# A change to a kernel

A Trainium2 kernel in Tile. Each change is traced through the code before it is run; then its result is given, and at the end why.

## The inputs

From the reference program:

~~~python
D_MODEL = 1024
BATCH = 1
SEQ = 512
DEPTH = 2
N_MIXERS = 2
N_MLA = (DEPTH + 1) // 2
N_GLA = DEPTH // 2
MLA_HEADS = 8
QK_NOPE = 128
QK_ROPE = 64
V_HEAD = 128
Q_LORA = 384
KV_LORA = 256
ROPE_THETA = 10000.0
Q_BLOCK = 128
GLA_HEADS = 4
GLA_DK = D_MODEL // 2
GLA_DV = D_MODEL
GLA_HEAD_K = GLA_DK // GLA_HEADS
GLA_HEAD_V = GLA_DV // GLA_HEADS
GATE_RANK = 16
GATE_NORMALIZER = 16.0
CHUNK = 64
D_FF = 4 * D_MODEL
EPS = 1e-6
kernel_name = "hybrid_mla_gla_sqrelu_trunk"
_drawn_inputs = setup_inputs
def setup_inputs(seed: int = 0) -> dict:
    key = jax.random.key(seed)
    ks = jax.random.split(key, 20)
    def w(k, n, fan_in, fan_out):
        return jax.random.normal(k, (n, fan_in, fan_out), jnp.float32) * (fan_in ** -0.5)
    def gain(k, shape):
        return 1.0 + 0.01 * jax.random.normal(k, shape, jnp.float32)
    x = jax.random.normal(ks[0], (BATCH, SEQ, D_MODEL), jnp.float32)
    positions = jnp.broadcast_to(jnp.arange(SEQ, dtype=jnp.int32), (BATCH, SEQ))
    gla_in_width = 2 * GLA_DK + 2 * GLA_DV + GATE_RANK
    return {
        "x": x,
        "positions": positions,
        "norm_mix": gain(ks[1], (DEPTH, D_MODEL)),
        "norm_mlp": gain(ks[2], (DEPTH, D_MODEL)),
        "mla_w_in": w(ks[3], N_MLA, D_MODEL, Q_LORA + KV_LORA + QK_ROPE),
        "mla_q_norm": gain(ks[4], (N_MLA, Q_LORA)),
        "mla_w_uq": w(ks[5], N_MLA, Q_LORA, MLA_HEADS * (QK_NOPE + QK_ROPE)),
        "mla_kv_norm": gain(ks[6], (N_MLA, KV_LORA)),
        "mla_w_ukv": w(ks[7], N_MLA, KV_LORA, MLA_HEADS * (QK_NOPE + V_HEAD)),
        "mla_w_o": w(ks[8], N_MLA, MLA_HEADS * V_HEAD, D_MODEL),
        "gla_w_in": w(ks[9], N_GLA, D_MODEL, gla_in_width),
        "gla_w_gk_up": w(ks[10], N_GLA, GATE_RANK, GLA_DK),
        "gla_b_gk": 0.1 * jax.random.normal(ks[11], (N_GLA, GLA_DK), jnp.float32),
        "gla_g_norm": gain(ks[12], (N_GLA, GLA_HEAD_V)),
        "gla_w_o": w(ks[13], N_GLA, GLA_DV, D_MODEL),
        "mlp_w_up": w(ks[14], DEPTH, D_MODEL, D_FF),
        "mlp_w_down": w(ks[15], DEPTH, D_FF, D_MODEL),
        "final_norm": gain(ks[16], (D_MODEL,)),
    }
def setup_inputs(seed=0):
    import zlib
    import numpy as np
    out = dict(_drawn_inputs(seed))
    spreads = {}
    factors = {'norm_mix': 6.273,
     'norm_mlp': 4.299,
     'mla_q_norm': 8.0,
     'mla_kv_norm': 8.0,
     'gla_b_gk': 2.922,
     'gla_g_norm': 8.0,
     'final_norm': 5.697}
    for name, (base, spread) in spreads.items():
        noise = np.random.default_rng([zlib.crc32(name.encode()), seed]).standard_normal(out[name].shape)
        drawn = base * np.exp(spread * noise) if base else spread * noise
        out[name] = __import__('jax').numpy.asarray(drawn.astype(out[name].dtype))
    for name, factor in factors.items():
        out[name] = (out[name] * factor).astype(out[name].dtype)
    return out
~~~

## The kernel

This version passes the check below. Parts that the changes do not touch are left out, as marked.

~~~python
from contextlib import ExitStack, nullcontext
from fractions import Fraction
import numpy as np
import concourse.bass as bass
import concourse.tile as tile
from concourse import mybir
from concourse._compat import with_exitstack
from concourse.masks import make_identity
F32 = mybir.dt.float32
F32R = mybir.dt.float32r
BF16 = mybir.dt.bfloat16
I32 = mybir.dt.int32
AF = mybir.ActivationFunctionType
ALU = mybir.AluOpType
AX = mybir.AxisListType
P = 128
D = 1024
S = 512
NT = S // P
ND = D // P
FF = 4096
FB = 512
TH = S // 2
MH = 8
NOPE = 128
ROPE = 64
VD = 128
QL = 384
KL = 256
GH = 4
DK = 512
HV = 256
RANK = 16
EPS = 1e-6
PACE = 1.27
Q_PART = 0.75
SCALE = (Q_PART / (NOPE + ROPE)) ** 0.5
GSCALE = 1.0 / 16.0
NEG = -1.0e30
MAGIC = 12582912.0
GAINS = ["norm_mix", "norm_mlp", "mla_q_norm", "mla_kv_norm", "gla_b_gk", "final_norm", "gla_g_norm"]
GAIN_COL = {"mix": 0, "mlp": 16, "qn": 32, "kvn": 35, "bgk": 37, "fin": 41, "gn": 49}
N_GAIN = 51
@with_exitstack
def trunk_kernel(ctx: ExitStack, tc: tile.TileContext, t_in: dict, out: bass.AP, out_row: bass.AP):
    nc = tc.nc
    PE, ACT, DVE, POOL, SP = nc.tensor, nc.scalar, nc.vector, nc.gpsimd, nc.sync
    const = ctx.enter_context(tc.tile_pool(name="const", bufs=1))
    sb = ctx.enter_context(tc.tile_pool(name="sb", bufs=1))
    count = [0]
    def uname(s):
        count[0] += 1
        return f"{s}_{count[0]}"
    BANKS = {False: {"a": 2, "b": 3, "c": 3}, True: {"b": 3, "c": 1}}
    psum = {}
    def psum_layout(paired):
        if psum:
            psum["es"].close()
        es = psum["es"] = ExitStack()
        psum["pool"] = es.enter_context(
            tc.tile_pool(name=uname("psum"), bufs=1, space=bass.MemoryType.PSUM, reuse_waits="tile")
        )
        psum["banks"] = BANKS[paired]
    def bank(tag):
        return psum["pool"].tile([P, 512], F32, tag=f"ps_{tag}", bufs=psum["banks"][tag], name=uname("ps"))
    def two_banks(tag):
        return psum["pool"].tile([P, 1024], F32, tag=f"ps_{tag}", bufs=1, name=uname("ps2"))
    def split_banks(tag):
        t = two_banks(tag)
        return [t[:, :512], t[:, 512:]]
    ctx.callback(lambda: psum["es"].close())
    psum_layout(False)
    def tmp(shape=(P, 512), dt=F32):
        return sb.tile(list(shape), dt, tag="tmp", bufs=6, name=uname("tmp"))
    def slot(tag, shape=(P, 512)):
        return sb.tile(list(shape), F32R, tag=f"set_{tag}", bufs=16, name=uname("set"))
    def both_parts():
        return sb.tile([P, 2, S], F32R, tag="set_A", bufs=8, name=uname("set"))
    def f(ap):
        return ap.bitcast(F32)
    def split(src, hi, lo, hi_eng=ACT, lo_eng=DVE, order=lambda i: i):
        if hi_eng is ACT:
            order(ACT.activation(hi, src, AF.Copy))
        else:
            hi_eng.tensor_copy(hi, src)
        lo_eng.tensor_tensor(lo, src, f(hi), ALU.subtract)
    def mm3(psum, w, x, start, stop):
        wh, wl = w
        xh, xl = x
        PE.matmul(psum, wh, xh, start=start, stop=False)
        PE.matmul(psum, wh, xl, start=False, stop=False)
        PE.matmul(psum, wl, xh, start=False, stop=stop)
    table = [None]
    def exp_set():
        table[0] = tc.keep_in_program_order(ACT.preload_act_table_set("natural_log_exp_and_others"))
    def act_e(*a, **k):
        with tc.issue_after(table[0].ins):
            return ACT.activation(*a, **k)
    ident = const.tile([P, P], F32, name="ident")
    make_identity(nc, ident)
    def tr(psum, src):
        PE.transpose(psum, src, ident[: src.shape[0], : src.shape[0]])
    def load(src, a, n):
        raw = sb.tile([P, a, n], F32, tag="wraw", bufs=2, name=uname("wraw"))
        SP.dma_start(raw, src)
        return raw
    def piece(raw, a, n, order=lambda i: i):
        hi = sb.tile([P, a, n], F32R, tag="wh", bufs=3, name=uname("wh"))
        lo = sb.tile([P, a, n], F32R, tag="wl", bufs=3, name=uname("wl"))
        split(raw, hi, lo, order=order)
        return hi, lo
    def cut(pair, *idx):
        return tuple(t[idx] for t in pair)
    rope_es = ExitStack()
    rk = rope_es.enter_context(tc.tile_pool(name="rope_keep", bufs=1, reuse_waits="tile"))
    gains = const.tile([P, N_GAIN + NT + 32], F32, name="gains")
    pos_i = gains[:, N_GAIN : N_GAIN + NT].bitcast(I32)
    invf = gains[:, N_GAIN + NT :]
    xall = const.tile([P, ND, S], F32, name="xT")
    xT = [xall[:, j] for j in range(ND)]
    x_in = t_in["x"].rearrange("(j p) t -> p j t", p=P)
    def load_x(q, j):
        q.dma_start(xall[:, j], x_in[:, j])
    eps_t = const.tile([P, 1], F32, name="eps_t")
    DVE.memset(eps_t, EPS)
    one_t = const.tile([P, 1], F32, name="one_t")
    DVE.memset(one_t, 1.0)
    ones_r = const.tile([P, P], F32R, name="ones128")
    ones128 = f(ones_r)
    DVE.memset(ones128, 1.0)
    ident_b = rk.tile([P, P], BF16, name="ident_b")
    DVE.tensor_copy(ident_b, ident)
    causal = rk.tile([P, P], BF16, name="causal")
    DVE.memset(causal, 0.0)
    POOL.affine_select(causal, causal, [[-1, P]], ALU.is_ge, NEG, base=0, channel_multiplier=1)
    def inv_tile(n, pool):
        t = pool.tile([P, P], F32R, name=f"inv{n}")
        DVE.memset(f(t), 1.0 / n)
        return t
    inv_dr = inv_tile(D, const)
    inv_d = f(inv_dr)
    RB = 32
    row_eps = rk.tile([3 * RB, 1], F32, name="row_eps")
    row_mix = rk.tile([3 * RB, 1], F32, name="row_mix")
# ... lines 145 to 147 left out
    def row_weights(name, r, v):
        t = rk.tile([P, 3 * RB], F32R, name=name)
        DVE.memset(f(t), 0.0)
        DVE.memset(f(t)[:, r * RB : (r + 1) * RB], v)
        return t
    mean_kv = row_weights("mean_kv", 0, 1.0 / KL)
    mean_q = row_weights("mean_q", 1, Q_PART / QL)
    def gcol(name, j):
        c = GAIN_COL[name] + j
        return gains[:, c : c + 1]
    def rsqrt(r, m, n, eps=eps_t):
        rows = r.shape[0]
        l = tmp((rows, n))
        act_e(l, m, AF.Ln, bias=eps)
        y0 = tmp((rows, n))
        act_e(y0, l, AF.Exp, scale=-0.5)
        a = tmp((rows, n))
        DVE.scalar_tensor_tensor(a, m, EPS if eps is eps_t else eps, y0, ALU.add, ALU.mult)
        b = tmp((rows, n))
        DVE.scalar_tensor_tensor(b, a, -0.5, y0, ALU.mult, ALU.mult)
        DVE.scalar_tensor_tensor(r, b, 1.5, y0, ALU.add, ALU.mult)
    def parts_of(acc, room):
        parts = room(), room()
        split(acc, *parts)
        return parts
    class Norm:
        def __init__(self, n_tiles, inv, gname, g0):
            self.n, self.inv, self.g, self.g0 = n_tiles, inv, gname, g0
            self.acc = None
            self.out = [None] * n_tiles
            self.parts = [None] * n_tiles
            self.copies = [None] * n_tiles
            self.seen = 0
            self.room = lambda: tmp(dt=F32R)
        def square(self, src):
            if self.seen == 0:
                self.acc = sb.tile([P, S], F32, tag="acc", bufs=2, name=uname("acc"))
                i = ACT.activation(self.acc, src, AF.Square)
            else:
                s = tmp()
                i = ACT.activation(s, src, AF.Square)
                DVE.tensor_tensor(self.acc, self.acc, s, ALU.add)
            self.seen += 1
            if self.seen == self.n:
                self.close()
            return i
        def scaled(self, j, src, order=lambda i: i):
            parts = self.parts[j] = both_parts()
            hi, lo = parts[:, 0], parts[:, 1]
            g = gcol(self.g, self.g0 + j)
            self.copies[j] = order(ACT.activation(hi, src, AF.Copy, scale=g))
            DVE.scalar_tensor_tensor(lo, src, g, f(hi), ALU.mult, ALU.subtract)
            self.out[j] = (hi, lo)
        def add(self, j, src):
            self.scaled(j, src)
            self.square(src)
        def close(self):
            self.sums = parts_of(self.acc, self.room)
        def finish(self):
            m = bank("c")
            for i in range(2):
                PE.matmul(m, self.inv, self.sums[i], start=i == 0, stop=i == 1)
            r = sb.tile([P, S], F32, tag="rstd", bufs=2, name=uname("rstd"))
            rsqrt(r, m, S)
            self.rstd = r
            return r
    def sm(n):
        return sb.tile([P, n], F32, tag="sm", bufs=10, name=uname("sm"))
    def small_rstd(ms, n, scale):
# ... lines 217 to 226 left out
        r = sb.tile([P, n], F32, tag="srstd", bufs=4, name=uname("srstd"))
# ... lines 228 to 231 left out
    def rope_turns():
        sh = (P, NT, 32)
        es = ExitStack()
        rp = es.enter_context(tc.tile_pool(name="rope", bufs=1, reuse_waits="tile"))
        def tmp(shape, dt=F32):
            return rp.tile(list(shape), dt, tag="rope", bufs=8, name=uname("rope"))
# ... lines 238 to 249 left out
        for _ in range(4):
            e = 0
            while frac * 2**e < 2048:
                e += 1
            c.append(Fraction(int(frac * 2**e), 2**e))
            frac -= c[-1]
        c = [float(v) for v in c]
        def wrap(t):
            m = part
            POOL.tensor_scalar(m, t, 1.0, MAGIC, ALU.mult, ALU.add)
            POOL.tensor_scalar(m, m, 1.0, -MAGIC, ALU.mult, ALU.add)
            POOL.tensor_tensor(t, t, m, ALU.subtract)
# ... lines 262 to 271 left out
        r = rk.tile([P, 2, NT, 32], F32, name="rope_turns")
# ... lines 273 to 279 left out
    def rope_tables(r, rx):
        tabs = rk.tile([P, 2, NT, 32], F32, name="rope_tabs")
        tc.keep_in_program_order(ACT.activation(tabs, r, AF.Sin, scale=2.0 * float(np.pi)))
        exp_set()
        tabs_q = rk.tile([P, 2, NT, 32], F32, name="rope_tabs_q")
        DVE.tensor_scalar(tabs_q, tabs, SCALE, None, ALU.mult)
        DVE.tensor_tensor(tabs, tabs, rx.unsqueeze(1).unsqueeze(3).to_broadcast([P, 2, NT, 32]), ALU.mult)
        return tabs[:, 0], tabs[:, 1], tabs_q[:, 0], tabs_q[:, 1]
    def a_type(psum, w, x, start=True, stop=True, cols=slice(None)):
        nk = len(x)
        for k in range(nk):
            mm3(psum, cut(w, slice(None), k, cols), x[k], start and k == 0, stop and k == nk - 1)
    def a_pair(psums, w, nrm):
        for k in range(ND):
            if k == 5:
                nrm.finish()
            for j in range(2):
                mm3(psums[j], cut(w[j], slice(None), k), nrm.out[k], k == 0, k == ND - 1)
    def col_chunk(w2d, c0, n):
        return load(w2d[:, c0 : c0 + n].rearrange("(k p) n -> p k n", p=P), w2d.shape[0] // P, n)
    def mla(layer, nrm, first, pools):
# ... lines 301 to 303 left out
        X = nrm.out
        (es, keep), (pre, pp) = pools
        def latent(psum, g, hi, lo, acc):
            ACT.activation(hi, psum, AF.Copy, scale=g)
            sq = tmp() if acc else f(slot("B"))
            ACT.activation(sq, psum, AF.Square)
            DVE.scalar_tensor_tensor(lo, psum, g, f(hi), ALU.mult, ALU.subtract)
            if acc:
                DVE.tensor_tensor(acc[0], acc[0], sq, ALU.add)
            else:
                acc.append(sq)
            return hi, lo
        kv_sq, q_sq = [], []
        CKV, CVL, CQ = [], [], []
        def latent_q(psum):
            j = len(CQ)
            hi, lo = (keep.tile([P, S], F32R, tag=f"cq{j}{x}", name=f"cq{j}{x}") for x in "hl")
            CQ.append(latent(psum, gcol("qn", 3 * layer + j), hi, lo, q_sq))
# ... lines 322 to 328 left out
        KH = ND // 2
        raw = sb.tile([P, ND, 256], F32, tag="wraw", bufs=2, name=uname("wraw"))
# ... lines 331 to 354 left out
        wr = sb.tile([P, ND, 2, ROPE], F32R, tag="wh", bufs=3, name="w_kr")
# ... lines 356 to 362 left out
        kr = pp.tile([P, S], F32, tag="kr", name="kr")
# ... lines 364 to 375 left out
        rows = sb.tile([3 * RB, S], F32, tag="rstd", bufs=2, name=uname("rstd"))
        rsqrt(rows, means, S, row_eps)
        raw = sb.tile([P, 2, MH, VD], F32, tag="wraw", bufs=2, name="wraw_v")
# ... lines 379 to 381 left out
        V = [[None, None] for _ in range(NT)]
        VP = []
        def evac_v(t, hf, p):
            r = cols[:, t, 0:1]
            if t == NT - 1:
                V[t][hf] = f(both_parts()[:, 0])
                ACT.activation(V[t][hf], p, AF.Copy, scale=r)
                return
            parts = both_parts()
            hi, lo = parts[:, 0], parts[:, 1]
            ACT.activation(hi, p, AF.Copy, scale=r)
            DVE.scalar_tensor_tensor(lo, p, r, f(hi), ALU.mult, ALU.subtract)
            V[t][hf] = (hi, lo)
        for t in range(NT):
            tk = slice(t * P, (t + 1) * P)
            for hf in range(2):
# ... lines 398 to 400 left out
                if (t, hf) == (1, 1):
# ... lines 402 to 404 left out
                    cols = keep.tile([P, NT, 3], F32, tag="cols", name="cols")
# ... lines 406 to 409 left out
                elif t < 2:
                    VP.append((t, hf, p))
                else:
                    evac_v(t, hf, p)
            if t == 1:
                r_kv = sb.tile([P, S], F32, tag="rstd", bufs=2, name=uname("rstd"))
                for i in range(P // RB):
                    SP.dma_start(r_kv[i * RB : (i + 1) * RB], rows[:RB])
                for j in range(2):
                    y = tmp()
                    DVE.scalar_tensor_tensor(y, pkv[j], gcol("kvn", 2 * layer + j), r_kv, ALU.mult, ALU.mult)
                    hi, lo = (keep.tile([P, S], F32R, tag=f"ckv{j}{x}", name=f"ckv{j}{x}") for x in "hl")
# ... lines 422 to 432 left out
        raw = sb.tile([P, 3, MH, ROPE], F32, tag="wraw", bufs=2, name="wraw_qr")
# ... lines 434 to 449 left out
        def project(h, tag="a"):
            if h % 4 == 0:
                raw = sb.tile([P, 3, 4, NOPE], F32, tag="wraw", bufs=2, name=uname("wraw_qn"))
# ... lines 453 to 455 left out
                raw = sb.tile([P, 2, 4, NOPE], F32, tag="wraw", bufs=2, name=uname("wraw_kn"))
# ... lines 457 to 465 left out
            for name, w, c, X_ in (("q", wn["p"], (h % 2) * P, CQ), ("k", wk["p"], (h % 4) * P, CKV)):
                p = bank(tag)
                a_type(p, w, X_, cols=slice(c, c + P))
                c0 = P if name == "q" else 0
                full = keep.tile([P, P], F32, tag=name + "f", bufs=2, name=uname(name + "f"))
                hi, lo = (keep.tile([P, S - c0], F32R, tag=name + x, bufs=2, name=uname(name + x)) for x in "hl")
                if name == "q":
                    ACT.activation(hi, p[:, c0:], AF.Copy, scale=SCALE)
                    ACT.activation(full, p[:, :P], AF.Copy, scale=SCALE)
                    DVE.scalar_tensor_tensor(lo, p[:, c0:], SCALE, f(hi), ALU.mult, ALU.subtract)
                else:
                    ACT.activation(hi, p, AF.Copy)
                    ACT.activation(full, p[:, :P], AF.Copy)
# ... lines 479 to 484 left out
        def afterwards():
            return tc.issue_after(started[0]) if started else nullcontext()
        H = ROPE // 2
        cos, sin, cos_q, sin_q = tables
        def rotate(dst, src, c, s, shape, eng=DVE):
            ma, mb = tmp(shape), tmp(shape)
            DVE.tensor_tensor(ma, src, c, ALU.mult)
            eng.tensor_tensor(mb, src, s, ALU.mult)
            DVE.tensor_tensor(dst[:, :, 0], ma[:, :, 0], mb[:, :, 1], ALU.subtract)
            DVE.tensor_tensor(dst[:, :, 1], ma[:, :, 1], mb[:, :, 0], ALU.add)
# ... lines 495 to 506 left out
        KA = keep.tile([P, S], F32R, tag="KA", name="KA")
        KB = keep.tile([P, S], F32R, tag="KB", name="KB")
# ... lines 509 to 513 left out
        HH = MH // 2
        QR = [f(slot("B", (P, 2, HH, 2, H))) for _ in range(NT)]
        QST = {}
        def rotate_q(t, g):
            rotate(
                QR[t][:, g],
                qs[t].rearrange("p (g h a c) -> p g h a c", g=2, h=HH, a=2)[:, g],
                cos_q[:, t].unsqueeze(1).unsqueeze(1).to_broadcast([P, HH, 2, H]),
                sin_q[:, t].unsqueeze(1).unsqueeze(1).to_broadcast([P, HH, 2, H]),
                (P, HH, 2, H),
                POOL if g else DVE,
            )
        def turn_q(h):
            p = bank("c")
            for t in range(NT):
                tr(p[:, t * P : (t + 1) * P], QR[t][:, h // HH, h % HH : h % HH + 2].rearrange("p h a c -> p (h a c)"))
            for r in range(2):
                own, other = slice(r * ROPE, (r + 1) * ROPE), slice((1 - r) * ROPE, (2 - r) * ROPE)
                y = QST[h + r] = slot("B")
                ACT.activation(y[own], p[own], AF.Copy)
                DVE.tensor_tensor(y[other], p[own], f(y[own]), ALU.subtract)
# ... lines 535 to 539 left out
        ap = aes.enter_context(tc.tile_pool(name="mla_attn", bufs=1, reuse_waits="tile"))
        def scores(h, q, k):
# ... lines 542 to 544 left out
            for i in (0, 2, 1, 3):
# ... lines 546 to 548 left out
                if i == 0:
                    PE.matmul(o, q[2], k[2], start=True, stop=False)
                else:
                    qk = slice(tk.start - P, tk.stop - P)
                    PE.matmul(o, q[0][:, qk], k[0][:, :n], start=True, stop=False)
                    PE.matmul(o, q[0][:, qk], k[1][:, :n], start=False, stop=False)
                    PE.matmul(o, q[1][:, qk], k[0][:, :n], start=False, stop=False)
                PE.matmul(o, QST[h][:, tk], KA[:, :n], start=False, stop=False)
                PE.matmul(o, QST[h][:, tk], KB[:, :n], start=False, stop=True)
            stats = [sb.tile([P, 4], F32, tag="stat", bufs=8, name=uname("stat")) for _ in range(NT)]
            def mask(o, m):
                DVE.tensor_tensor(o, o, m, ALU.add)
            def top(i):
                st = stats[i]
                DVE.reduce_max(st[:, 0:1], outs[i], AX.X, negate=True)
                DVE.tensor_tensor(st[:, 3:4], st[:, 0:1], cols[:, i, 1:2], ALU.mult)
            mask(both.rearrange("p (a c) -> p a c", a=4)[:, 0:4:3], causal.unsqueeze(1).to_broadcast([P, 2, P]))
# ... lines 566 to 571 left out
            for i in (0, 2, 1, 3):
                st = stats[i]
                e = ap.tile([P, (i + 1) * P], F32, tag=f"pr{i}", bufs=1, name=uname("pr"))
# ... lines 575 to 581 left out
        O = [None] * MH
        def turn(probs):
            PT = []
            for js in ((0,), (1,), (2, 3)):
                p = bank("c")
                c, cols = 0, []
                for j in js:
                    cols.append(slice(c, c + S - j * P))
                    for i in range(j, NT):
                        tr(p[:, c : c + P], probs[i][:, j * P : (j + 1) * P])
                        c += P
                last = cols.pop() if js[-1] == NT - 1 else None
                n = cols[-1].stop
                hi = ap.tile([P, n], F32R, tag=f"PTh{js[0]}", bufs=1, name=uname("PTh"))
                lo = ap.tile([P, n], F32R, tag=f"PTl{js[0]}", bufs=1, name=uname("PTl"))
# ... lines 597 to 599 left out
                if last:
                    full = ap.tile([P, P], F32, tag="PTf", bufs=1, name=uname("PTf"))
# ... lines 602 to 604 left out
        def values(h, PT):
            o = bank("c")
            for j in range(NT):
                vs = slice((h % 4) * VD, (h % 4 + 1) * VD)
                if j < NT - 1:
                    mm3(o[:, j * P :], cut(V[j][h // 4], slice(None), vs), PT[j], j == 0, False)
                else:
                    PE.matmul(o[:, j * P :], V[j][h // 4][:, vs], PT[j], start=False, stop=True)
            hi, lo = slot("B"), slot("B")
            ACT.activation(hi, o, AF.Copy)
            DVE.tensor_tensor(lo, o, f(hi), ALU.subtract)
            O[h] = (hi, lo)
        probs = scores(0, *proj[0])
        turn_q(2)
        for h in range(MH):
# ... lines 620 to 630 left out
            PT = turn(probs)
# ... lines 632 to 637 left out
    def out_start(w2d, X, n):
        raw = col_chunk(w2d, 0, 256)
        w = [piece(raw[:, :, j * P : (j + 1) * P], ND, P) for j in range(2)]
        ps_ = [bank("a"), bank("a")]
        def mms(ks):
            for k in ks:
                for j in range(2):
                    mm3(ps_[j], cut(w[j], slice(None), k), X[k], k == 0, k == ND - 1)
        mms(range(n))
        return ps_, lambda: mms(range(n, ND))
    def out_proj(w2d, X, nxt, begun=None):
        for c in range(4):
            if c == 0:
                ps_, rest = begun or out_start(w2d, X, 0)
                rest()
            else:
                raw = col_chunk(w2d, c * 256, 256)
                w = [piece(raw[:, :, j * P : (j + 1) * P], ND, P) for j in range(2)]
# ... lines 656 to 662 left out
    def mlp(layer, nrm, tag, nxt, final=False):
        w_up, w_dn = t_in["mlp_w_up"][layer], t_in["mlp_w_down"][layer]
        X = nrm.out
        NB = FF // FB
        es = ExitStack()
        fast = es.enter_context(tc.tile_pool(name=f"fast{layer}", bufs=1, reuse_waits="tile"))
        def up():
            hid = []
            for c in range(2):
# ... lines 672 to 674 left out
                if c == 0:
                    a_pair(ps_, w, nrm)
                else:
                    for j in range(2):
                        a_type(ps_[j], w[j], X)
# ... lines 680 to 689 left out
        def down(b, hid):
            for c in range(2):
                src = w_dn[b * FB : (b + 1) * FB, c * 512 : (c + 1) * 512].rearrange("(k p) n -> p k n", p=P)
                if c == 0 and b < NB - 1:
                    raw = fast.tile([P, 4, 512], F32, tag="raw", name=uname("raw"))
                    SP.dma_start(raw, src)
                else:
                    raw = load(src, 4, 512)
                for g in range(2):
                    w = piece(raw[:, :, g * 256 : (g + 1) * 256], 4, 256)
                    for j in range(2):
# ... lines 701 to 704 left out
                        if b == NB - 1:
                            nxt.add(m, xT[m])
                        yield
        def down_final(b, hid):
            W = []
# ... lines 710 to 724 left out
            for t in (2, 3):
                tk = slice(t * P, (t + 1) * P)
                ps_ = [bank("ac"[t % 2]) for _ in range(2)]
                for c in range(2):
                    for j in range(4):
                        PE.matmul(ps_[c][:, j * P : (j + 1) * P], xT[c * 4 + j][:, tk], ident, start=j == 0, stop=False, is_transpose=True, skip_group_check=True)
                    for k in range(4):
                        w, x = cut(hid[k], slice(None), tk), W[c * 4 + k]
                        for n, (a, b_) in enumerate(((w[0], x[0]), (w[0], x[1]), (w[1], x[0]))):
                            PE.matmul(ps_[c], a, b_, start=False, stop=k == 3 and n == 2, skip_group_check=True)
                    if (t, c) == (2, 0):
                        nxt.mean()
# ... lines 737 to 740 left out
        KH = ND // 2
        def comb():
            return fast.tile([P, KH, 256], F32, tag="comb", bufs=4, name=uname("comb"))
        quad = {}
        def quadrants():
# ... lines 746 to 758 left out
            for name, t in (("T2", t2), ("T3", t3), ("T1", t1), ("T4", t4)):
                parts = fast.tile([P, KH, 2, TH], F32R, tag=name, name=uname(name))
                split(t, parts[:, :, 0], parts[:, :, 1])
                quad[name] = [parts[:, k] for k in lead]
        def up_fast(b, others):
# ... lines 764 to 767 left out
            def product(t, a, q, start):
                w = piece(a, KH, 256)
                for j in range(2):
                    o = t[:, j * 512 : (j + 1) * 512]
                    for k in range(KH):
                        wh, wl = cut(w, slice(None), k, slice(j * P, (j + 1) * P))
                        x = quad[q][k]
                        PE.matmul(o.rearrange("p (h t) -> p h t", h=2), wh, x, start=start and k == 0, stop=False, skip_group_check=True)
                        PE.matmul(o[:, :TH], wl, x[:, 0], start=False, stop=k == KH - 1, skip_group_check=True)
            def parts(t):
                v = t.rearrange("p (j h t) -> p h j t", j=2, h=2)
                return v[:, 0], v[:, 1]
            def by_tile(v):
                return v.rearrange("p (j t) -> p j t", j=2)
            def total(t, term=None):
                high, low = parts(t)
                r = tmp()
                if term is None:
                    ACT.activation(by_tile(r), low, AF.Copy)
                else:
                    DVE.tensor_tensor(by_tile(r), low, by_tile(term), ALU.add)
                DVE.tensor_tensor(by_tile(r), high, by_tile(r), ALU.add)
                return r
            def finish(c, half, tk):
                c3 = by_tile(c)
                DVE.scalar_tensor_tensor(c3, c3, 0.0, nrm.rstd[:, tk].unsqueeze(1).to_broadcast([P, 2, TH]), ALU.max, ALU.mult)
                ACT.activation(c, c, AF.Square)
                for j in range(2):
                    hi, lo = halves[2 * half + j]
                    split(c3[:, j], hi[:, tk], lo[:, tk])
            z, y = two_banks("z"), two_banks("y")
            product(z, a11, "11", True)
            others(1)
            p1 = total(z)
            s1, s2 = comb(), comb()
            DVE.tensor_tensor(s1, a21, a22, ALU.add)
            DVE.tensor_tensor(s2, s1, a11, ALU.subtract)
            product(y, a12, "21", True)
            c11 = total(y, p1)
            product(z, s2, "T2", False)
# ... lines 808 to 810 left out
            s4 = comb()
            with tc.issue_after(quad["hid"]) if b == 1 else nullcontext():
                DVE.tensor_tensor(s4, a12, s2, ALU.subtract)
                DVE.tensor_tensor(a21, a11, a21, ALU.subtract)
            product(z, a21, "T3", False)
            v = total(z)
            y = two_banks("y")
            product(y, s1, "T1", True)
            others(1)
            c22 = total(y, v)
# ... lines 821 to 831 left out
        for b in range(NB):
            if b + 1 < NB:
                tiles = down(b, hid)
                def others(n):
                    for _ in range(n):
                        next(tiles)
# ... lines 838 to 840 left out
            if final:
                psum_layout(False)
                down_final(b, hid)
            else:
                for _ in down(b, hid):
                    pass
    def gla(layer, nrm, vtag, ytag):
# ... lines 848 to 850 left out
        X = nrm.out
        es = ExitStack()
        gp = es.enter_context(tc.tile_pool(name="gla", bufs=1, reuse_waits="tile"))
        def b_type(c0, hf, done):
            banks = [bank("b"), bank("b"), bank("b"), bank("ac"[hf])]
            def mms(w, kk, k, t):
                xk = cut(X[k], slice(None), slice(t * P, (t + 1) * P))
                mm3(banks[t], xk, cut(w, slice(None), kk), k == 0, k == ND - 1)
            for kc in range(2):
# ... lines 860 to 862 left out
                for g in range(2):
                    w = piece(raw[:, 2 * g : 2 * g + 2], 2, 512)
                    k0 = kc * 4 + g * 2
                    if k0 + 2 < ND:
                        for kk in range(2):
                            for t in range(NT):
                                mms(w, kk, k0 + kk, t)
                            yield
                    else:
                        for t in range(NT):
                            for kk in range(2):
                                mms(w, kk, k0 + kk, t)
                            done(t, banks[t])
                            if t % 2:
                                yield
        G = {}
        def g_done(hf):
            G[hf] = gp.tile([P, NT, 2, HV], F32, tag="g", bufs=1, name=f"g{hf}")
            def done(t, p):
                s = G[hf][:, t]
                with tc.high_priority():
                    tc.keep_in_program_order(
                        ACT.activation(s.rearrange("p a b -> p (a b)"), p, AF.Silu, scale=rtok[:, t : t + 1])
                    )
                    if t == NT - 1:
                        exp_set()
                if t == NT - 1:
                    gdone.add(hf)
            return done
        qk = {}
        def proj_qk(c):
            raw = col_chunk(w_in, c * 256, 256)
            w = [piece(raw[:, :, j * P : (j + 1) * P], ND, P) for j in range(2)]
            ps_ = [bank("b" if c == 2 else "a") for _ in range(2)]
            if c == 0:
                a_pair(ps_, w, nrm)
            for j in range(2):
# ... lines 900 to 902 left out
                if c < 2:
                    t = gp.tile([P, NT, 192], F32, tag="q", bufs=3, name=f"q{2 * c + j}")
                    p3, r3 = (v.rearrange("p (t c) -> p t c", t=NT) for v in (p, nrm.rstd))
                    DVE.scalar_tensor_tensor(t[:, :, :P], p3, float(P) ** -0.5, r3, ALU.mult, ALU.mult)
                else:
                    t = gp.tile([P, 2 * S], F32, tag="qk", bufs=2, name=f"qk{2 * c + j}")
                    DVE.tensor_tensor(t[:, S:], p, nrm.rstd, ALU.mult)
                qk[2 * c + j] = t
                yield
        for _ in proj_qk(0):
            pass
# ... lines 914 to 917 left out
        rtok = sb.tile([P, NT], F32, tag="rtok", name="rtok")
# ... lines 919 to 922 left out
        wa = sb.tile([P, ND, 3, 2, RANK], F32R, tag="wl", bufs=3, name="wa")
# ... lines 924 to 941 left out
        DVE.tensor_tensor(av[R2 : 2 * R2], ay[R2 : 2 * R2], f(av[R2 : 2 * R2]), ALU.subtract)
        vdone, gdone = set(), set()
        V = [[None, None] for _ in range(NT)]
        def v_done(hf):
            def done(t, p):
                hi, lo = slot(vtag), slot(vtag)
                r = rtok[:, t : t + 1]
                ACT.activation(hi, p, AF.Copy, scale=r)
                DVE.scalar_tensor_tensor(lo, p, r, f(hi), ALU.mult, ALU.subtract)
                V[t][hf] = (hi, lo)
                if t == NT - 1:
                    vdone.add(hf)
            return done
        B = {}
        def gates(h):
            p = bank("c")
            PE.matmul(p, wg[:, h * P : (h + 1) * P], av, start=True, stop=True)
            bcol = gcol("bgk", 4 * layer + h)
            l = tmp()
            ACT.activation(l, p, AF.Abs, bias=bcol)
            m_ = tmp()
            DVE.tensor_scalar(m_, p, bcol, 0.0, ALU.add, ALU.min)
            act_e(l, l, AF.Exp, scale=-1.0)
            act_e(l, l, AF.Ln, bias=one_t)
            T = gp.tile([P, 2 * S], F32, tag="T", bufs=3, name=uname("T"))
            DVE.tensor_tensor(T[:, :S], m_, l, ALU.subtract)
            n = S
            c = 0
            D_ = {}
            while n >= 4:
                D_[S // n] = T[:, c : c + n]
                if n > 4:
                    pair_ = T[:, c : c + n].rearrange("p (n a) -> p n a", a=2)
                    DVE.tensor_tensor(T[:, c + n : c + n + n // 2], pair_[:, :, 0], pair_[:, :, 1], ALU.add)
                c += n
                n //= 2
            act_e(T[:, :c], T[:, :c], AF.Exp, scale=GSCALE)
            B[h] = D_
        A_of = [gp.tile([P, S], F32, tag=f"A{i}", name=f"A{i}") for i in range(2)]
        for A in A_of:
            POOL.memset(A, 0.0)
        AT = {}
        def levels(h):
            q, both, T, A = qk[h], qk[4 + h], B[h], A_of[h % 2]
            qd, k = both[:, :S], both[:, S:]
            at = AT[h] = {}
            def crossing(m):
                v = both[:, m : 2 * S - m].rearrange("p (a x) -> p a x", a=2)
                return v.rearrange("p a (n c) -> p a n c", c=m)[:, :, ::2]
            def grow(m):
                if m == 1:
                    DVE.tensor_tensor(qd.rearrange("p (t c) -> p t c", t=NT), q[:, :, :P], T[1].rearrange("p (t c) -> p t c", t=NT), ALU.mult)
                    return
                g = m // 2
                v = crossing(g)
                d = T[g].rearrange("p (n a) -> p a n", a=2)
                DVE.tensor_tensor(v, v, d.unsqueeze(3).to_broadcast([P, 2, S // m, g]), ALU.mult)
            def two_tiles(k, moving, evacuate):
                for t0 in (0, 2):
                    p = bank("c")[:, :384].rearrange("p (t c) -> p t c", t=2)
                    for t in (t0, t0 + 1):
                        PE.matmul(p[:, t - t0], k[:, t * P : (t + 1) * P], moving[:, t], start=True, stop=True)
                    evacuate(p, A.rearrange("p (t c) -> p t c", t=NT)[:, t0 : t0 + 2])
            def pairs():
                grow(1)
                later = qd.rearrange("p (t n a) -> p t n a", t=NT, a=2)[:, :, :, 1]
                ACT.activation(q[:, :, P:], later, AF.Copy)
                def evacuate(p, a):
                    DVE.copy_predicated(a, ident_i.unsqueeze(1).to_broadcast([P, 2, P]), p[:, :, :P])
                    odd = a.rearrange("p t (n b) -> p t n b", b=2)[:, :, :, 1]
                    DVE.copy_predicated(odd, mask_1.unsqueeze(1).to_broadcast([P, 2, 64]), p[:, :, P:])
                return lambda: two_tiles(k, q, evacuate)
# ... lines 1014 to 1021 left out
                def evacuate(p, a):
                    g = P // (4 * m)
                    a4 = a.rearrange("p t (g c) -> p t g c", g=g)
                    p4 = p.rearrange("p t (g c) -> p t g c", g=g)
                    for i, c in ((1, 0), (2, 3), (3, 5)):
                        w = (4 - i) * m
                        mask = masks[m][:, :, :w].unsqueeze(1).to_broadcast([P, 2, g, w])
                        DVE.copy_predicated(a4[:, :, :, i * m :], mask, p4[:, :, :, c * m : c * m + w])
                return lambda: two_tiles(k, q, evacuate)
            def halves(m):
                e = gp.tile([P, 2, 256], F32, tag="E", bufs=1, name=uname("E"))
                ACT.activation(e.rearrange("p a (n c) -> p a n c", c=m), crossing(m), AF.Copy)
                def products():
                    p = bank("c")[:, :256]
                    n2 = 64 // m
                    for g in range(2):
                        sl = slice(g * P, (g + 1) * P)
                        PE.matmul(p[:, sl], e[:, 1, sl], e[:, 0, sl], start=True, stop=True)
                    pg = p.rearrange("p (g r c) -> p r g c", g=2, c=m)
                    Ag = A.rearrange("p (g b c) -> p b g c", b=2, c=P)
# ... lines 1042 to 1045 left out
                    if m == 64:
                        AD = tuple(gp.tile([P, NT, P], F32R, tag=x, bufs=2, name=uname(x)) for x in ("ADh", "ADl"))
                        split(A.rearrange("p (t c) -> p t c", t=NT), *AD)
                        for t in range(NT):
                            at[(t, t)] = cut(AD, slice(None), t)
                return products
            def turned():
                at["D"] = gp.tile([P, NT], F32, tag="D", bufs=2, name=uname("D"))
                DVE.tensor_copy(at["D"], T[P])
                e = gp.tile([P, 2 * S], F32R, tag="T", bufs=3, name=uname("qd"))
                at["q"] = e[:, : S - P], e[:, S : 2 * S - P]
                split(qd[:, P:], *at["q"])
                def products():
                    p = bank("c")[:, : S - P]
                    for i in range(NT - 1):
                        tr(p[:, i * P : (i + 1) * P], k[:, i * P : (i + 1) * P])
                    at["k"] = tuple(gp.tile([P, S - P], F32R, tag=x, bufs=2, name=uname(x)) for x in ("kth", "ktl"))
                    split(p, *at["k"])
                return products
            yield pairs
            for grown, level in (
                ((2,), lambda: fours(2)),
# ... lines 1068 to 1071 left out
            ):
                def stage(grown=grown, level=level):
                    for m in grown:
                        grow(m)
                    return level()
                yield stage
        Y = [None] * ND
        def head_values(h):
            vs = slice((h % 2) * HV, (h % 2 + 1) * HV)
            return [cut(V[j][h // 2], slice(None), vs) for j in range(NT)]
        def tile_of(pair, i):
            return cut(pair, slice(None), slice(i * P, (i + 1) * P))
        def states(h):
            at, v = AT[h], head_values(h)
            first, last = bank("c"), bank("c")
            sums = [first[:, :HV], first[:, HV:], last[:, :HV]]
            for i, o in enumerate(sums):
                mm3(o, tile_of(at["k"], i), v[i], True, True)
            at["S"] = []
            for i, o in enumerate(sums):
                if i:
                    s = tmp((P, HV))
                    DVE.tensor_tensor(s, o, decayed, ALU.add)
                    o = s
                if i < NT - 2:
                    decayed = tmp((P, HV))
                    ACT.activation(decayed, o, AF.Copy, scale=at["D"][:, i + 1 : i + 2])
                parts = gp.tile([P, 2, HV], F32R, tag="S", bufs=3, name=uname("S"))
                split(o, parts[:, 0], parts[:, 1])
                at["S"].append((parts[:, 0], parts[:, 1]))
        def add(h, i, w, x, start, stop):
            for n, (a, b_) in enumerate(((w[0], x[0]), (w[0], x[1]), (w[1], x[0]))):
                PE.matmul(AT[h]["o"][i], a, b_, start=start and n == 0, stop=stop and n == 2, skip_group_check=True)
        def own_tiles(h):
            at, v = AT[h], head_values(h)
            banks = [bank(tag) for tag in ("bb", "bc", "aa", "bb")[h]]
            at["o"] = [banks[i // 2][:, (i % 2) * HV : (i % 2 + 1) * HV] for i in range(NT)]
            for i in range(NT):
                add(h, i, at[(i, i)], v[i], i % 2 == 0, i == 0)
        def past(h):
            at, hf = AT[h], h // 2
            at["ms"] = sb.tile([P, NT], F32, tag="gms", bufs=2, name=uname("gms"))
            for i in range(NT):
                if i:
                    add(h, i, tile_of(at["q"], i - 1), at["S"][i - 1], False, True)
                if i % 2:
                    for r in (i - 1, i):
                        sq = tmp((P, HV))
                        ACT.activation(sq, at["o"][r], AF.Square, accum_out=at["ms"][:, r : r + 1])
                        g = G[hf][:, r, h % 2, :]
                        DVE.tensor_tensor(g, at["o"][r], g, ALU.mult)
        def head_norm(h):
            r = small_rstd(AT[h]["ms"], NT, 1.0 / HV)
            for i in range(NT):
                g = G[h // 2][:, i, h % 2, :]
                if i % 2:
                    ACT.activation(g, g, AF.Copy, scale=r[:, i : i + 1])
                else:
                    DVE.tensor_scalar(g, g, r[:, i : i + 1], 0.0, ALU.mult, ALU.add)
        def gather(h):
            hf = h // 2
            for c in range(2):
                p = bank("c")
                for i in range(NT):
                    tr(p[:, i * P : (i + 1) * P], G[hf][:, i, h % 2, c * P : (c + 1) * P])
                hi, lo = slot(ytag), slot(ytag)
                gn = gcol("gn", 2 * layer + c)
                ACT.activation(hi, p, AF.Copy, scale=gn)
                DVE.scalar_tensor_tensor(lo, p, gn, f(hi), ALU.mult, ALU.subtract)
                Y[2 * h + c] = (hi, lo)
        def proj():
            parts = {
                "v": lambda: b_type(2 * DK, 0, v_done(0)),
                "g": lambda: b_type(2 * DK + D, 0, g_done(0)),
                "q": lambda: proj_qk(1),
                "k": lambda: proj_qk(3),
                "V": lambda: b_type(2 * DK, 1, v_done(1)),
                "G": lambda: b_type(2 * DK + D, 1, g_done(1)),
            }
            for c in "vgqkVG":
                for _ in parts[c]():
                    yield 2 if c in "qk" else 1
        def heads():
            for h in (0, 2):
                while any(i not in qk for i in (h, h + 1, 4 + h, 5 + h)):
                    yield
                late = None
                for two in zip(levels(h), levels(h + 1)):
                    for stage in two:
                        products = stage()
                        if late:
                            late()
                        late = products
                        yield
                late()
                yield
                while h // 2 not in vdone:
                    yield
                def run(*stages):
                    for stage, r in stages:
                        stage(r)
                        yield
                yield from run((states, h), (own_tiles, h), (states, h + 1))
                while h // 2 not in gdone:
                    yield
                yield from run((own_tiles, h + 1), (past, h))
                if h == 0:
                    gates(2)
                yield from run((past, h + 1))
                if h == 0:
                    gates(3)
                yield from run((head_norm, h), (head_norm, h + 1))
                if h:
                    begun.append(out_start(w_o, Y, 4))
                yield from run((gather, h), (gather, h + 1))
        begun = []
        gates(0)
        for _ in rest:
            pass
        gates(1)
        main, side = proj(), heads()
        pace = 0.0
        for units in main:
            pace += PACE * units
            while pace >= 1:
                next(side, None)
                pace -= 1
        for _ in side:
            pass
        es.close()
        return Y, begun[0]
    raw0 = sb.tile([P, ND, 256], F32, tag="wraw", bufs=2, name="wraw_ckv")
    src0 = t_in["mla_w_in"][0][:, QL : QL + KL].rearrange("(k p) n -> p k n", p=P)
    def load_part(k0, k1):
        SP.dma_start(raw0[:, k0:k1], src0[:, k0:k1])
# ... lines 1207 to 1220 left out
    for _ in range(9):
        PE.matmul(warm[:, :P], ones128, ones128, start=True, stop=True)
    w0 = []
    for k0, k1 in ((0, 1), (1, 2), (2, 4), (4, 6), (6, 8)):
# ... lines 1225 to 1229 left out
    for name in ("mla_keep", "mla_pre"):
        pool_es = ExitStack()
        mla_pools.append((pool_es, pool_es.enter_context(tc.tile_pool(name=name, bufs=1, reuse_waits="tile"))))
# ... lines 1233 to 1237 left out
    ident_i = const.tile([P, P], I32, name="ident_i")
    DVE.tensor_copy(ident_i, ident)
    def block_mask(name, m, blocks, group):
        n = P // group
        t = tmp((P, n, blocks, m))
        POOL.memset(t, 1.0)
        POOL.affine_select(t, t, [[-group, n], [-m, blocks], [0, m]], ALU.is_ge, 0.0, base=0, channel_multiplier=1)
        POOL.affine_select(t, t, [[group, n], [m, blocks], [0, m]], ALU.is_ge, 0.0, base=m - 1, channel_multiplier=-1)
        mk = const.tile([P, n, blocks * m], I32, name=name)
        POOL.tensor_copy(mk, t.rearrange("p n b c -> p n (b c)"))
        return mk
    mask_1 = block_mask("mask1", 1, 1, 2).rearrange("p n c -> p (n c)")
    masks = {m: block_mask(f"mask{m}", m, 3, 4 * m) for m in (2, 8)}
    n_mix1 = Norm(ND, inv_dr, "mix", ND)
    psum_layout(True)
    mlp(0, n_mlp0, "B", n_mix1)
    psum_layout(False)
# ... lines 1255 to 1257 left out
    class Final:
        def __init__(self):
            self.es = ExitStack()
            self.out = None
        def add(self, m):
            if self.out is None:
                pool = self.pool = self.es.enter_context(tc.tile_pool(name="fin", bufs=1, reuse_waits="tile"))
                self.out = [pool.tile([P, 2, TH], F32, tag=f"o{c}", name=f"o{c}") for c in range(ND // 2)]
                self.gain = pool.tile([P, D], F32, name="fin_gain")
                SP.dma_start(self.gain, t_in["fin_row"].to_broadcast([P, D]))
                DVE.tensor_scalar(self.gain, self.gain, -0.5, None, ALU.mult)
            src = xT[m][:, :TH]
            if m == 0:
                self.acc = sb.tile([P, TH], F32, tag="acc", bufs=2, name=uname("acc"))
                ACT.activation(self.acc, src, AF.Square)
            else:
                sq = tmp((P, TH))
                ACT.activation(sq, src, AF.Square)
                DVE.tensor_tensor(self.acc, self.acc, sq, ALU.add)
                if m == ND - 1:
                    self.sums = parts_of(self.acc, lambda: tmp((P, TH), F32R))
            ACT.activation(self.out[m // 2][:, m % 2], src, AF.Copy, scale=gcol("fin", m))
        def mean(self):
            self.ms = bank("b")[:, :TH]
            for i in range(2):
                PE.matmul(self.ms, inv_dr, self.sums[i], start=i == 0, stop=i == 1)
        def finish(self):
            r = sb.tile([P, TH], F32, tag="rstd", bufs=2, name=uname("rstd"))
            rsqrt(r, self.ms, TH)
            o_out = out.rearrange("(j p) t -> p j t", p=P)
            for c in range(ND // 2):
                y = self.out[c]
                for j in range(2):
                    DVE.tensor_tensor(y[:, j], y[:, j], r, ALU.mult)
                SP.dma_start(o_out[:, 2 * c : 2 * c + 2], y)
        def row(self, t, c, p):
            first, second = slice(0, 512), slice(512, D)
            if c == 0:
                self.y = self.pool.tile([P, D], F32, tag=f"row{t}", name=f"fin_row{t}")
# ... lines 1297 to 1312 left out
            for eng, q, cs in ((ACT, ACT, slice(0, 256)), (DVE, SP, slice(256, D))):
                if eng is ACT:
                    ACT.activation(y[:, cs], y[:, cs], AF.Copy, scale=r)
                else:
                    DVE.tensor_scalar(y[:, cs], y[:, cs], r, None, ALU.mult)
                q.dma_start(o[:, cs], y[:, cs])
    fin = Final()
    psum_layout(True)
    mlp(1, n_mlp1, "B", fin, True)
    fin.es.close()
_INS = [
# ... lines 1324 to 1326 left out
_INV_FREQ = [
# ... lines 1328 to 1336 left out
def build(nc, shapes):
    args = {}
    for name, (shape, dt) in shapes.items():
        args[name] = nc.dram_tensor(f"in_{name}_dram", shape, dt, kind="ExternalInput").ap()
    o = nc.dram_tensor("out_0_dram", (D, TH), F32, kind="ExternalOutput").ap()
    o_row = nc.dram_tensor("out_1_dram", (TH, D), F32, kind="ExternalOutput").ap()
    with tile.TileContext(nc) as tc:
        trunk_kernel(tc, args, o, o_row)
def layout(inputs):
    arrs = {n: np.ascontiguousarray(inputs[n]) for n in _INS}
    arrs["x"] = np.ascontiguousarray(np.asarray(inputs["x"])[0].T)
    gains = np.concatenate([np.asarray(inputs[n]).reshape(-1, P) for n in GAINS]).T
    positions = np.ascontiguousarray(np.asarray(inputs["positions"]).reshape(NT, P).T)
    inv_freq = np.array([[float.fromhex(v) for v in _INV_FREQ]] * P, dtype=np.float32)
    arrs["gains"] = np.ascontiguousarray(np.concatenate([gains, positions.view(np.float32), inv_freq], axis=1))
    arrs["fin_row"] = np.ascontiguousarray(np.asarray(inputs["final_norm"]).reshape(1, D))
    return arrs
def kernel(**inputs):
    import concourse.bacc as _bacc
    from concourse.bass_utils import run_bass_kernel_spmd as _run
    nc = _bacc.Bacc("TRN2", target_bir_lowering=False, num_devices=1)
    arrs = layout(inputs)
    build(nc, {n: (a.shape, mybir.dt.from_np(a.dtype)) for n, a in arrs.items()})
    r = _run(nc, [{f"in_{n}_dram": a for n, a in arrs.items()}], core_ids=[0])
    o = r.results[0]
    return np.ascontiguousarray(np.concatenate([o["out_0_dram"].T, o["out_1_dram"]]))[None]
~~~

## The check

Each version is built for the chip and then run in the instruction-level simulator with its race detector on. The run must end, and the outputs must be finite and agree with the reference within bounds. A version can fail by a data race, a semaphore race, a deadlock, NaN or inf, wrong values, a read of memory that it has not written, or a refusal by the build. The simulator fills memory that was never written with NaN and refuses most reads of bytes that still belong to an earlier tile. Tile gives a tile its slot at its first write; tiles of one tag take their slots in the order in which the code first writes them, while other ready work may be reordered; a deadlock over slots is found when the kernel is built. The race detector takes semaphore waits and drains, with what follows from them, as order. Queue order serves between TensorE's matmuls and transposes, except in the row-tile case below; on another engine it does not order a compute instruction's write after an earlier compute instruction's read, whatever the distance. It also counts as data races, when nothing orders them, two engines on one PSUM bank and 32-partition quadrant, reads included; two matmuls from different row tiles of one tiling mode into one bank and quadrant; and two Pool instructions in which different Q7 cores both read or both write the same 16 partitions, the cores being counted from each operand's start partition. A wait on an engine's compute instruction covers its earlier compute instructions. Most reads of SBUF or PSUM bytes last written under another tensor's name are refused, padding included.

## Change 1, to the kernel above

~~~diff
--- before.py
+++ after.py
@@ -1109,11 +1109,13 @@
             for i in range(NT):
                 add(h, i, at[(i, i)], v[i], i % 2 == 0, i == 0)
         def past(h):
+            at = AT[h]
+            for i in range(1, NT):
+                add(h, i, tile_of(at["q"], i - 1), at["S"][i - 1], False, True)
+        def gated(h):
             at, hf = AT[h], h // 2
             at["ms"] = sb.tile([P, NT], F32, tag="gms", bufs=2, name=uname("gms"))
             for i in range(NT):
-                if i:
-                    add(h, i, tile_of(at["q"], i - 1), at["S"][i - 1], False, True)
                 if i % 2:
                     for r in (i - 1, i):
                         sq = tmp((P, HV))
@@ -1171,15 +1173,18 @@
                     for stage, r in stages:
                         stage(r)
                         yield
-                yield from run((states, h), (own_tiles, h), (states, h + 1))
-                while h // 2 not in gdone:
-                    yield
-                yield from run((own_tiles, h + 1), (past, h))
                 if h == 0:
+                    while 0 not in gdone:
+                        yield
+                    yield from run((states, 0), (own_tiles, 0), (states, 1), (own_tiles, 1), (past, 0), (gated, 0))
                     gates(2)
-                yield from run((past, h + 1))
-                if h == 0:
+                    yield from run((past, 1), (gated, 1))
                     gates(3)
+                else:
+                    yield from run((states, 2), (own_tiles, 2), (past, 2), (states, 3))
+                    while 1 not in gdone:
+                        yield
+                    yield from run((gated, 2), (own_tiles, 3), (past, 3), (gated, 3))
                 yield from run((head_norm, h), (head_norm, h + 1))
                 if h:
                     begun.append(out_start(w_o, Y, 4))
~~~

### Trace

1. The hunks, in order.
- Hunk 1: `past(h)` keeps only the TensorE adds, i = 1..3, into `AT[h]["o"]`. A new `gated(h)` takes the "gms" tile, the four squares and the four products with `G[hf]`.
- Hunk 2: the stage order in `heads()` changes. For h = 0 the `gdone` test moves ahead of `states(0)`, and `gated` follows each `past`. For h = 2, `past(2)` moves before `states(3)`, the `gdone` test comes after `states(3)`, and `gated(2)` precedes `own_tiles(3)`.
- Touched: PSUM tags a(2), b(3), c(3); pool tags "g"(1), "S"(3), "T"(3), "gms"(2), "tmp"(6), `set_` slots. No shape changes.

2. Does `past` still cover the same adds? The old loop skipped i = 0 by `if i:`. The new one runs `range(1, NT)` with the same operands `tile_of(at["q"], i - 1)`, `at["S"][i - 1]`: q columns 0:128, 128:256, 256:384 of 384. Names: `at` is set in both functions and `hf` in `gated`, its only user. The first trip is i=1 with S[0], the last i=3 with S[2]. It closes.

3. Accumulation state. `own_tiles` writes i=0 with start, i=1 without, i=2 with start in the second bank, i=3 without. Each start clears its whole bank's bits, so tile 1 overwrites on clear bits and its later adds accumulate. Could an add precede a start in its bank? `own_tiles(h)` is emitted whole before `past(h)` in both branches, and TensorE matmuls complete in program order. No start comes after the first `past` add. Formerly the squares of tiles 0 and 1 sat between add(1) and add(2), in another bank than adds 2 and 3; now they follow all the adds. The values read are the same.

4. Is an ACT or DVE read able to meet a TensorE write in one bank? The squares and products read `at["o"][r]`, through which the adds write, so Tile tracks the dependency per bank and emits waits. The Trainium skill's PSUM page makes a collision a matter of bank and quadrant. Any same-bank reads by ACT (Square) and DVE (product) exist as before, on the same tensor, and are serialised by those bank-level dependencies. Pool has no part in the moved code.

5. `G` before its write? `gated(0)` and `gated(1)` read G[0]; the h=0 branch first spins on `while 0 not in gdone`. `gated(2)` and `gated(3)` follow `while 1 not in gdone`. `g_done` adds hf at t == 3, after all four Silu writes are emitted. The moved `past(2)`, now ahead of the test, reads no G. It closes.

6. Now the interleaving, since "g" has one slot. G[1]'s first write needs every G[0] reader able to run; otherwise `b_type` could sit on three b banks while heads wait for b. Main units: v 1–8, g 9–16, q 17–20, k 21–24, V 25–32, G 33–40, taking 8 yields per `b_type` (6 + 2) and two yields of weight 2 per `proj_qk`. `PACE` is 1.27. Part of `levels` is left out; its printed list suggests about six stages, hence 12 yields plus one for `late()`, 13 steps.

7. h = 0 by hand. Steps 14–19 spin on gdone. Unit 16 gives 20.32, so step 20 is `states(0)`; 21 `own_tiles(0)`; 22 `states(1)`; 23 `own_tiles(1)`; 24 `past(0)`; 25 `gated(0)`; 26 `gates(2)`, `past(1)`; 27 `gated(1)`; 28 `gates(3)`, `head_norm(0)`; 29 `head_norm(1)`; 30 `gather(0)`; 31 `gather(1)`. Unit 24 is 30.48 and unit 25 is 31.75. So the last G[0] reader is emitted at unit 25, while `b_type` G takes banks at 33 and first writes G[1] near 39. A longer `levels` is absorbed by the spin up to step 19, with slack beyond it.

8. Banks in that window. g has ended at unit 16, so b is free for "bb" plus the b of "bc". Does `states(1)` jam c? It holds the c bank `first` until its first "S" tile gets a slot, and that needs `past(0)`'s read of S(0). `own_tiles(1)` takes another c. `past(0)` needs no new bank: it needs the q parts, S(0) and the first two b banks. It runs, S frees, c frees. `gates(2)` asks for c only afterwards in the code. Meanwhile `proj_qk` uses a only. V's `b_type` at unit 25 waits for b until `gated(0)` and `gated(1)`, both already emitted. No cycle.

9. "tmp" during that jam: `states(1)` can hold its first decayed tile while its first S tile waits for a slot. The decayed tiles are consumed by the next sums. `gated(0)` is not needed to free S, only `past(0)`, which uses no tmp. The split leaves this chain as it was.

10. "T": T0, T1, e0, e1, T2, T3, e2, e3 in three slots. T2 takes what T0/T1 leave after `turned`; T3 needs e0, last read in `past(0)`, emitted before `gates(3)`; e2 needs e1, last read in `past(1)`, also emitted earlier. The order of first writes is unchanged.

11. h = 2. Levels occupy steps 32–44 (unit 35 is 44.45). Step 45 `states(2)` comes at unit 36, 46 `own_tiles(2)` at 37, 47 `past(2)` and 48 `states(3)` at 38, 49 spins at 39, and 50 is `gated(2)` at unit 40 (50.8), where gdone holds 1. `b_type` G holds b×3 and one c, leaving two c: exactly `first` and `last` of `states(2)`, then those of `states(3)`. S(3) needs `past(2)`, which is now emitted earlier. "aa": `proj_qk(3)` ended at unit 24, and hf=1 takes "c", not "a". Held until `gated(2)`, they block only `out_start`, emitted later. `own_tiles(3)` waits for G's b banks, whose Silu reads are already in the code.

12. Could `gated(2)` be stuck? It needs G[1], whose slot needs `gather(0)` and `gather(1)`, emitted at steps 30–31. They use c and `ytag` slots. The call's tags are in left-out lines. If `ytag` equals `vtag`, the order stays V hf0 (8), Y heads 0–1 (8), then V hf1 at units 31–32, as before, because the gathers end by unit 25. "gms": ms0 and ms1 are read by `head_norm` before ms2's first write. It closes.

13. Activation tables: would an `act_e` fall between the Silu writes of one g pass? Units 15 and 39 are the gaps; at 15 the side spins (steps 18, 19), at 39 step 49 spins. `gates(2)`, `gates(3)` and `head_norm` come after `exp_set()`. The moved `past(2)` and `states(3)` at unit 38 use only TensorE, DVE and ACT Copy.

14. Weighing: no fault found. The riskiest places are `gated(2)` holding "aa" while waiting for G[1], closed by `while 1 not in gdone` with G[0]'s readers already emitted, and the later h=0 sequence, closed by the 31-step count against unit 33. The left-out parts of `levels`, `small_rstd` and `proj_qk` leave a small risk of a slot deadlock. The forecast is a pass.

Verdict before the run: it passes the check (chance of passing: 88 in 100).

### Result

The version passed the check. It also gave the right result on a Trainium2 chip.

## Why change 1 passed

A near version read memory that it had not written, or went out of bounds:

~~~text
RuntimeError: Attempt to read data for sbuf tensor g0_5407 (id: 847) accessed memory that's potentially conflicting with
  - T4_521_2355 (line 760, id: 451)
~~~

From that version to this one:

~~~diff
--- before.py
+++ after.py
@@ -1175,4 +1175,6 @@
                         yield
                 if h == 0:
+                    while 0 not in gdone:
+                        yield
                     yield from run((states, 0), (own_tiles, 0), (states, 1), (own_tiles, 1), (past, 0), (gated, 0))
                     gates(2)
~~~

The place that could most easily break is `gated(0)`. It reads `G[0][:, r]` for r = 0 to 3, and those columns are written by the Silu activations of `g_done(0)`, which other code emits. Tile can only order a read after a write already emitted, so emission order decides (from the code and the message).

`g_done` calls `gdone.add(hf)` at `t == NT - 1`. The added `while 0 not in gdone:` holds the heads until then, and for h = 2 `while 1 not in gdone:` does the same. The old kernel had `while h // 2 not in gdone:` before `past`.

The near version lacks the h = 0 loop. With twelve level yields and one for `late()`, `states(0)` is step 14 and `gated(0)` is step 19. `PACE` gives 19.05 at unit 15, when `b_type` has handed over only t = 0 and 1. Tiles 2 and 3 of `g0` were then read with no write emitted. The message fits: a read of `g0_5407` meets bytes of `T4_521_2355`, an earlier tile of the MLP's fast pool. That t = 2 is the first bad read is likely; the message names no column.

With the loop, steps 14 to 19 spin and `gated(0)` is step 25, after unit 16 has emitted all four writes.

The trace in hindsight. The forecast was right. Step 5 decided it: G[0] and G[1] are read only after their `gdone` tests. Steps 7 and 11 give the numbers, and they recount: 20.32 at unit 16, step 31 at unit 25, step 50 at unit 40. Step 6 guessed six level stages from partly hidden lines; the near failure agrees, since a seventh stage would move `gated(0)` to step 21, at the yield that ends unit 18 (the q yields weigh 2), after the writes. Step 12 rested on a hidden `ytag`. The pass settles both slot doubts, "g" and "aa", for the build. Step 14 named `gated(2)` and the step count as riskiest and left out the h = 0 loop, which the near run shows to be essential.

To carry over. When interleaved Python generators emit a producer and its consumer, and stages move, count both to the consumer's first read and check that a completion test such as `gdone` stands before it in every branch.
